# A change to a kernel

A Trainium2 kernel in raw Bass. Each change is traced through the code before it is run; then its result is given, and at the end why.

## The inputs

From the reference program:

~~~python
D_MODEL = 1024
BATCH = 1
SEQ = 256
DEPTH = 2
CHUNK = 64
N_META = 16
BLOCK = 128
N_MIXERS = 3
HEAD_DIM = 64
N_HEADS = D_MODEL // HEAD_DIM
N_KV_HEADS = 4
KV_GROUP = N_HEADS // N_KV_HEADS
KV_DIM = N_KV_HEADS * HEAD_DIM
WINDOW = 128
WINDOW_CHUNKS = WINDOW // CHUNK
ROPE_THETA = 10000.0
D_LRU = D_MODEL
LRU_BLOCK = 256
N_LRU_BLOCKS = D_LRU // LRU_BLOCK
CONV_WIDTH = 4
LRU_C = 8.0
D_FF = 2816
RMS_EPS = 1e-6
N_SB = len(range(0, DEPTH, N_MIXERS))
N_SWA = len(range(1, DEPTH, N_MIXERS))
N_LRU = len(range(2, DEPTH, N_MIXERS))
kernel_name = "hybrid_chunk_causal_sb_swa_rglru_macaron"
_drawn_inputs = setup_inputs
def setup_inputs(seed: int = 0) -> dict:
    key = jax.random.key(seed)
    ks = jax.random.split(key, 20)
    def nrm(k, shape, fan_in):
        return jax.random.normal(k, shape, jnp.float32) * fan_in ** -0.5
    u = jax.random.uniform(ks[18], (N_LRU, D_LRU), jnp.float32, minval=0.9, maxval=0.999)
    a_base = u ** (1.0 / LRU_C)
    lru_lambda = jnp.log(a_base) - jnp.log1p(-a_base)
    return {
        "x": jax.random.normal(ks[0], (BATCH, SEQ, D_MODEL), jnp.float32),
        "meta_tokens": jax.random.normal(ks[1], (N_META, D_MODEL), jnp.float32),
        "norm_g": 1.0 + 0.05 * jax.random.normal(ks[2], (DEPTH, 6, D_MODEL), jnp.float32),
        "ffn_w_gate": nrm(ks[3], (DEPTH, 2, D_MODEL, D_FF), D_MODEL),
        "ffn_w_up": nrm(ks[4], (DEPTH, 2, D_MODEL, D_FF), D_MODEL),
        "ffn_w_down": nrm(ks[5], (DEPTH, 2, D_FF, D_MODEL), D_FF),
        "sb_w_in": nrm(ks[6], (N_SB, D_MODEL, 3 * D_MODEL), D_MODEL),
        "sb_w_out": nrm(ks[7], (N_SB, D_MODEL, D_MODEL), D_MODEL),
        "swa_w_in": nrm(ks[8], (N_SWA, D_MODEL, D_MODEL + 2 * KV_DIM), D_MODEL),
        "swa_sinks": 0.5 * jax.random.normal(ks[9], (N_SWA, N_HEADS), jnp.float32),
        "swa_w_out": nrm(ks[10], (N_SWA, D_MODEL, D_MODEL), D_MODEL),
        "lru_w_in": nrm(ks[11], (N_LRU, D_MODEL, 2 * D_LRU), D_MODEL),
        "lru_conv_w": nrm(ks[12], (N_LRU, CONV_WIDTH, D_LRU), CONV_WIDTH),
        "lru_conv_b": 0.01 * jax.random.normal(ks[13], (N_LRU, D_LRU), jnp.float32),
        "lru_w_a": nrm(ks[14], (N_LRU, N_LRU_BLOCKS, LRU_BLOCK, LRU_BLOCK), LRU_BLOCK),
        "lru_b_a": 0.01 * jax.random.normal(ks[15], (N_LRU, D_LRU), jnp.float32),
        "lru_w_x": nrm(ks[16], (N_LRU, N_LRU_BLOCKS, LRU_BLOCK, LRU_BLOCK), LRU_BLOCK),
        "lru_b_x": 0.01 * jax.random.normal(ks[17], (N_LRU, D_LRU), jnp.float32),
        "lru_lambda": lru_lambda,
        "lru_w_out": nrm(ks[19], (N_LRU, D_LRU, D_MODEL), D_LRU),
    }
def setup_inputs(seed=0):
    import zlib
    import numpy as np
    out = dict(_drawn_inputs(seed))
    spreads = {}
    factors = {'swa_sinks': 8.0}
    for name, (base, spread) in spreads.items():
        noise = np.random.default_rng([zlib.crc32(name.encode()), seed]).standard_normal(out[name].shape)
        drawn = base * np.exp(spread * noise) if base else spread * noise
        out[name] = __import__('jax').numpy.asarray(drawn.astype(out[name].dtype))
    for name, factor in factors.items():
        out[name] = (out[name] * factor).astype(out[name].dtype)
    return out
~~~

## The kernel

This version passes the check below. Parts that the changes do not touch are left out, as marked.

~~~python
from contextlib import ExitStack
import numpy as np
import concourse.bass as bass
from concourse import mybir
P = 128
D = 1024
KT = D // P
SEQ = 256
META = 16
L = META + SEQ
DEPTH = 2
FF = 2816
HD = 64
NH = D // HD
# ... lines 15 to 21 left out
PW = 2048
RAW_SLOTS = 2
SLOTS = 4
HALF = PW // 2
SB_KEY = [0, 128, L - P]
SB_Q0 = [0, 128, 256]
SB_COL = [16, 288, 0]
SB_W = 432
SB_PAD = P - 16
SW_TOKENS = [list(range(144)), list(range(META)) + list(range(80, L))]
SW_RUNS = [(0, 0, 144), (144, 0, META), (160, 80, 192)]
SW_KEYS = [len(t) for t in SW_TOKENS]
SW_COL = [0, 144]
SW_W = 352
SW_WIN = [(0, 0, 0), (0, 16, 112), (1, 0, 0), (1, 80, 48)]
SWA_PANELS = [4, 0, 1, 2, 3, 5]
SW_EXP, SW_LAG = 5, 8
CONST = {}
_at = 0
for _n, _w in (("ident", P), ("ones", P), ("mask_sb", SB_W), ("tri", P), ("mask_sw", SW_W),
               ("rot", P), ("cos", L), ("sin", L)):
# ... lines 43 to 49 stand in the diff
ACT = mybir.ActivationFunctionType
AX = mybir.AxisListType
class Sub:
    def __init__(self, u, kind, g0, n_in, n_out, t_in, t_out):
        self.u, self.kind, self.g0, self.n_in, self.n_out = u, kind, g0, n_in, n_out
        self.layer, self.part = u // 3, u % 3
        self.pre = (self.layer * 6 + 2 * self.part) * KT
        self.post = self.pre + KT
        self.t_in, self.t_out = t_in, t_out
        self.factor = 1.0 if self.part == 1 else 0.5
        self.g_out = g0 + n_in
        self.end = g0 + n_in + n_out
def plan():
    subs, g = [], 0
    for u, (kind, n_in, n_out) in enumerate([("ffn", 22, 11), ("sb", 12, 4), ("ffn", 22, 11),
                                             ("ffn", 22, 11), ("swa", 6, 4), ("ffn", 22, 11)]):
        subs.append(Sub(u, kind, g, n_in, n_out, META if u == 5 else 0, META if u >= 4 else 0))
        g += n_in + n_out
    return subs, g
SUBS, PANELS = plan()
BANK_IN = [(0, 1), (2, 3), (4, 5), (6, 7)]
BANK_OUT = [4, 5, 6, 7, 0, 1, 2, 3]
# ... lines 72 to 81 stand in the diff
            return ctx.enter_context(nc.sbuf_tensor(name, shape, dt))
        def sem(name):
            return ctx.enter_context(nc.semaphore(name))
        ps = ctx.enter_context(nc.psum_tensor("ps", [P, 8, 512], F32))
        const = sb("const", [P, CONST_W])
        raw = sb("raw", [P, RAW_SLOTS, PW])
        w_hi = sb("w_hi", [P, SLOTS, PW], F32R)
        w_lo = sb("w_lo", [P, SLOTS, PW], F32R)
        xT = sb("xT", [P, KT, L])
        y_hi = sb("y_hi", [P, KT, L], F32R)
        y_lo = sb("y_lo", [P, KT, L], F32R)
        fT = sb("fT", [P, KT, L])
        sq = sb("sq", [P, KT, L])
        gains = sb("gains", [P, DEPTH * 6 * KT])
        sinks = sb("sinks", [P, NH])
        rms_inv = sb("rms_inv", [P, L])
        pre_ms = sb("pre_ms", [P, L])
        pre_ln = sb("pre_ln", [P, L])
        eps_ms = sb("eps_ms", [P, L])
# ... lines 101 to 108 stand in the diff
            h_hi = ffn_sb("h_hi", [P, FF // P, L], F32R)
            h_lo = ffn_sb("h_lo", [P, FF // P, L], F32R)
            act = ffn_sb("act", [P, 2, 2, L])
            hid = ffn_sb("hid", [P, 2, 2, L])
        with ExitStack() as over:
            def mix_sb(name, shape, dt=F32):
                return over.enter_context(nc.sbuf_tensor(name, shape, dt))
            qkv = mix_sb("qkv", [P, 3 * KT, L])
            v_tok = mix_sb("v_tok", [P, 3, D])
# ... lines 118 to 137 left out
            inv = swa_sb("inv", [P, 2, 2, GROUP])
        def cst(name, rows=P, a=0, b=None):
            lo, hi = CONST[name]
# ... lines 141 to 161 stand in the diff
        hh_ready = sem("hh_ready")
        hl_ready = sem("hl_ready")
        f_done = sem("f_done")
# ... lines 165 to 173 left out
        x_ready = sem("x_ready")
# ... lines 175 to 210 left out
        stat = sem("stat")
        den_ready = sem("den_ready")
        inv_ready = sem("inv_ready")
        snk_sum = sem("snk_sum")
        snk_exp = sem("snk_exp")
# ... lines 216 to 224 stand in the diff
        def steps(eng, n, body):
            if n >= 8:
                with eng.Fori(0, n // 4) as it:
                    for i in range(4):
                        body(i, it)
                rest = range(n // 4 * 4, n)
            else:
                rest = range(n)
            for i in rest:
                body(i, 0)
        def n_split(t):
            return min(t.n_out - 1, PANELS - t.g_out - SLOTS)
# ... lines 237 to 291 stand in the diff
            nc.gpsimd.memset(sp[:, :, 0:SB_PAD], 0.0).then_inc(pad_zero, 1)
            nc.gpsimd.memset(w[:, :, 0:SB_PAD], 0.0).then_inc(pad_zero, 1)
            pool.wait_ge(const_in_sem, 16)
            for b in range(5):
# ... lines 296 to 300 left out
                nc.gpsimd.tensor_tensor(rot_c[:], qkv[:, 2 * b:2 * b + 2, :],
                                        spread(cst("cos"), 2, 0), ALU.mult).then_inc(rc_ready, 1)
                if b == 2:
                    pool.wait_ge(proj_drained, drained_before[4] + 6)
                    pool.wait_ge(win_zero, 1)
                    for n, (c, k0, zero) in enumerate(SW_WIN):
                        tokens = SW_TOKENS[c][k0 + zero:k0 + P]
                        cut = [i for i in range(len(tokens)) if i == 0 or tokens[i] != tokens[i - 1] + 1] + [len(tokens)]
                        for i0, i1 in zip(cut, cut[1:]):
                            cp = nc.gpsimd.tensor_copy(v_win[:, :, n, zero + i0:zero + i1],
                                                       qkv[:, 10:12, tokens[i0]:tokens[i0] + i1 - i0])
                        cp.then_inc(win_ready, 1)
        @block.scalar
        def _(a):
# ... lines 315 to 334 stand in the diff
                    nc.scalar.activation(fT[:, 4 * c:4 * c + 4, t0:L], xT[:, 4 * c:4 * c + 4, t0:L],
                                         ACT.Square).then_inc(x_sq, 1)
                conv_hi(SUBS[b].g0 + 3)
                a.wait_ge(pre_var, b + 1)
                nc.scalar.activation(pre_ln[:, t0:L], pre_ms[:, t0:L], ACT.Ln).then_inc(pre_log, 1)
                a.wait_ge(pre_log, b + 1)
# ... lines 341 to 356 stand in the diff
                    base = pairs_before[t.u]
                    def in_step(i, it):
                        conv_hi(t.g0 + i + 4, it)
# ... lines 360 to 364 left out
                        else:
                            a.wait_ge(h_ready, base + j + 1 + 2 * it)
                            nc.scalar.copy(h_hi[:, bass.ds(2 * j + 4 * it, 2), t.t_in:L],
                                           hid[:, j % 2, :, t.t_in:L]).then_inc(hh_ready, 1)
                    steps(a, 22, in_step)
                elif t.kind == "sb":
# ... lines 371 to 373 left out
                    for n in range(0, 6, 2):
                        a.wait_ge(v_turned, n + 1)
                        nc.scalar.copy(v_tok[:, n // 2, 0:512], ps[:, 2 + n, :]).then_inc(v_saved_a, 1)
                    for st in range(NH + 5):
# ... lines 378 to 387 left out
                        if st >= 5 and (st - 5) % 2 == 1:
                            q = (st - 5) // 2
                            a.wait_ge(o_done, 2 * q + 2)
                            nc.scalar.copy(y_hi[:, q, :], ps[:, 4 + q % 2, 0:L]).then_inc(oh_ready, 1)
                    conv_hi(t.g_out + 3)
                else:
# ... lines 394 to 414 left out
                    def save_o(q):
                        a.wait_ge(o_done, NH + 2 * q + 2)
                        nc.scalar.copy(y_hi[:, q, META:L], ps[:, 6 + q % 2, 0:256]).then_inc(oh_ready, 1)
                    for st in range(NH + SW_LAG + 3):
                        h = st - SW_LAG
                        if 0 <= h < NH:
                            a.wait_ge(pt_done, h + 1)
                            if h >= 2:
                                a.wait_ge(o_done, NH + h - 1)
                            nc.scalar.copy(p_t[:, h % 2], ps[:, 4 + h % 2, :]).then_inc(pt_saved, 1)
# ... lines 425 to 440 left out
                def save_f(n):
                    b0 = BANK_OUT[2 * n]
                    nc.scalar.copy(fT[:, 2 * n:2 * n + 2, t0:L], ps[:, b0:b0 + 2, t0:L]).then_inc(f_saved, 1)
                for n in range(3):
                    a.wait_ge(f_done, KT * k + 2 * n + 2)
                    b0 = BANK_OUT[2 * n]
                    nc.scalar.activation(sq[:, 2 * n:2 * n + 2, t0:L], ps[:, b0:b0 + 2, t0:L], ACT.Square)\
# ... lines 448 to 450 left out
                for d in range(6, 8):
                    a.wait_ge(f_done, KT * k + d + 1)
                    nc.scalar.activation(sq[:, d, t0:L], ps[:, BANK_OUT[d], t0:L], ACT.Square).then_inc(f_sq, 1)
                save_f(2)
                a.wait_ge(post_sum, k + 1)
                nc.scalar.activation(post_ln[:, t0:L], ps[:, BANK_POST, t0:L], ACT.Ln,
                                     scale=t.factor ** -2 / D).then_inc(post_log, 1)
                a.wait_ge(post_log, k + 1)
# ... lines 459 to 468 stand in the diff
                if g >= PANELS:
                    return
                for c in range(2):
                    part = slice(c * HALF, (c + 1) * HALF)
                    v.wait_ge(hi_ready, 2 * g + c + 1 + 8 * it)
                    nc.vector.tensor_tensor(w_lo[:, g % SLOTS, part], raw[:, g % RAW_SLOTS, part],
                                            w_hi[:, g % SLOTS, part].bitcast(F32), ALU.subtract).then_inc(lo_ready, 1)
            def y_low(b, d):
                t0 = SUBS[b].t_in
                v.wait_ge(yh_ready, KT * b + d + 1)
                nc.vector.scalar_tensor_tensor(
                    out=y_lo[:, d, t0:L], in0=xT[:, d, t0:L],
                    scalar=gains[:, SUBS[b].pre + d:SUBS[b].pre + d + 1],
                    in1=y_hi[:, d, t0:L].bitcast(F32), op0=ALU.mult, op1=ALU.subtract).then_inc(yl_ready, 1)
            def pre_norm(b):
# ... lines 484 to 486 left out
                for n, m in enumerate((4, 2, 1)):
                    nc.vector.tensor_tensor(fT[:, 0:m, t0:L], fT[:, 0:m, t0:L], fT[:, m:2 * m, t0:L],
                                            ALU.add).then_inc(x_acc, 1)
                    v.wait_ge(x_acc, 3 * b + n + 1)
                conv_lo(t.g0 + 3)
                v.wait_ge(pre_sum, b + 1)
                nc.vector.tensor_scalar(pre_ms[:, t0:L], ps[:, BANK_PRE, t0:L], 1.0 / D, EPS,
                                        ALU.mult, ALU.add).then_inc(pre_var, 1)
                v.wait_ge(pre_var, b + 1)
                nc.vector.tensor_scalar(eps_ms[:, t0:L], pre_ms[:, t0:L], EPS, None, ALU.mult).then_inc(eps_ready, 1)
# ... lines 497 to 510 stand in the diff
            for t in SUBS:
                if t.kind == "ffn":
                    base = pairs_before[t.u]
                    t0 = t.t_in
                    def in_step(i, it):
                        j = i // 2
                        b0 = BANK_IN[i % 4][0]
                        v.wait_ge(panel_done, t.g0 + i + 1 + 4 * it)
# ... lines 519 to 534 left out
                else:
# ... lines 536 to 545 left out
                    def drain(i, it):
                        b0 = BANK_IN[i % 4][0]
                        v.wait_ge(panel_done, t.g0 + i + 1 + 4 * it)
                        nc.vector.tensor_tensor(qkv[:, bass.ds(2 * i + 8 * it, 2), :], ps[:, b0:b0 + 2, 0:L],
                                                spread(rms_inv, 2, 0), ALU.mult).then_inc(proj_drained, 1)
                        if t.kind == "swa" and i == 3:
                            v.wait_ge(const_in_sem, 16)
# ... lines 553 to 561 left out
                    steps(v, 8 if t.kind == "sb" else 0, drain)
                    for i in range(8 if t.kind == "sb" else 0, t.n_in):
                        drain(i, 0)
                if t.kind == "sb":
                    v.wait_ge(const_in_sem, 16)
# ... lines 567 to 605 left out
                elif t.kind == "swa":
                    v.wait_ge(const_in_sem, 16)
                    def mask_scores(h):
# ... lines 609 to 612 left out
                        nc.vector.scalar_tensor_tensor(out=s[:, gq % 3, h % GROUP], in0=ps[:, h % 4, 0:SW_W],
                                                       scalar=SCALE, in1=cst("mask_sw"), op0=ALU.mult,
                                                       op1=ALU.add).then_inc(s_ready, 1)
                    def maxima(gq, half):
                        q, hs = gq % 2, slice(2 * half, 2 * half + 2)
                        v.wait_ge(s_ready, GROUP * gq + 2 * half + 2)
                        for c in range(2):
                            nc.vector.tensor_reduce(top[:, q, c, hs],
                                                    s[:, gq % 3, hs, SW_COL[c]:SW_COL[c] + SW_KEYS[c]],
# ... lines 622 to 627 stand in the diff
                        v.wait_ge(stat, 5 * gq + 5)
                        nc.vector.tensor_scalar(neg[:, q], top[:, q], -1.0, None, ALU.mult).then_inc(top_ready, 1)
                        v.wait_ge(top_ready, gq + 1)
                        nc.vector.tensor_tensor(snk[:, q], neg[:, q], sk, ALU.add).then_inc(snk_sum, 1)
                    def normalise(gq, half):
                        q, hs = gq % 2, slice(2 * half, 2 * half + 2)
                        v.wait_ge(snk_exp, gq + 1)
                        v.wait_ge(p_exp, 8 * gq + 4 * half + 4)
                        nc.vector.tensor_tensor(den[:, q, :, hs], tot[:, q, :, hs], snk[:, q, :, hs], ALU.add)\
                            .then_inc(den_ready, 1)
                        v.wait_ge(den_ready, 2 * gq + half + 1)
                        nc.vector.reciprocal(inv[:, q, :, hs], den[:, q, :, hs]).then_inc(inv_ready, 1)
                        v.wait_ge(inv_ready, 2 * gq + half + 1)
# ... lines 641 to 645 left out
                    def save_o(q):
                        v.wait_ge(oh_ready, 8 + q + 1)
                        nc.vector.tensor_tensor(y_lo[:, q, META:L], ps[:, 6 + q % 2, 0:256],
                                                y_hi[:, q, META:L].bitcast(F32), ALU.subtract).then_inc(ol_ready, 1)
# ... lines 650 to 674 left out
                if t.kind == "ffn":
                    nc.vector.scalar_tensor_tensor(out=sq[:, 0, t0:L], in0=eps_ms[:, t0:L], scalar=float(KT),
                                                   in1=sq[:, 0, t0:L], op0=ALU.mult, op1=ALU.add).then_inc(f_acc, 1)
# ... lines 678 to 682 left out
                nc.vector.tensor_tensor(sq[:, 0:2, t0:L], sq[:, 0:2, t0:L], sq[:, 4:6, t0:L],
                                        ALU.add).then_inc(f_acc, 1)
                v.wait_ge(f_acc, 4 * k + 3)
                nc.vector.tensor_tensor(sq[:, 0, t0:L], sq[:, 0, t0:L], sq[:, 1, t0:L], ALU.add).then_inc(f_acc, 1)
                for d in range(6, 8):
                    v.wait_ge(f_sq, 5 * k + d - 2)
                    nc.vector.tensor_copy(fT[:, d, t0:L], ps[:, BANK_OUT[d], t0:L]).then_inc(f_saved2, 1)
                v.wait_ge(post_ready, k + 1)
                v.wait_ge(f_saved, 3 * k + 3)
                v.wait_ge(f_saved2, 2 * k + 2)
# ... lines 693 to 699 stand in the diff
                for d in range(KT):
                    if d > 0:
                        u_of(d + 1)
                    v.wait_ge(u_ready, KT * k + d + 1)
                    nc.vector.scalar_tensor_tensor(out=xT[:, d, t0:L], in0=scaled[:, d % 2, t0:L],
                                                   scalar=gains[:, t.post + d:t.post + d + 1],
                                                   in1=xT[:, d, t0:L], op0=ALU.mult,
                                                   op1=ALU.add).then_inc(x_ready, 1)
# ... lines 708 to 714 stand in the diff
                        u_of(1)
                    elif t.u < 5:
                        y_low(t.u + 1, d - 1)
# ... lines 718 to 727 stand in the diff
                pc = slice(col, col + P)
# ... lines 729 to 749 stand in the diff
                for k in range(KT):
                    if k == KT - 1 and t.u:
                        pe.wait_ge(x_acc, 3 * t.u + 3)
# ... lines 753 to 760 stand in the diff
                            if k in (0, 4):
                                pe.wait_ge(lo_ready, 2 * g + 1 + k // 4)
# ... lines 763 to 769 left out
                        pe.wait_ge(yl_ready, KT * t.u + k + 1)
# ... lines 771 to 776 left out
                    else:
                        pe.wait_ge(yl_ready, KT * t.u + k + 1)
                        for i in range(head):
                            g = t.g0 + i
                            for c in range(2):
                                mm = three(ps[:, BANK_IN[i][c], t0:L], g % SLOTS, 256 * k + P * c,
                                           y_hi[:, k, t0:L], y_lo[:, k, t0:L], False, True)
                            mm.then_inc(panel_done, 1)
                def in_panel(i, it):
                    g = t.g0 + i
                    pe.wait_ge(lo_ready, 2 * g + 2 + 8 * it)
# ... lines 788 to 796 left out
                    for c in range(2):
                        for k in range(KT):
                            mm = three(ps[:, BANK_IN[i % 4][c], t0:L], g % SLOTS, 256 * k + P * c,
                                       y_hi[:, k, t0:L], y_lo[:, k, t0:L], k == 0, k == KT - 1)
                    mm.then_inc(panel_done, 1)
                def rotate(b):
                    if b == 0:
                        pe.wait_ge(const_in_sem, 16)
# ... lines 805 to 807 left out
                    for c in range(2):
                        mm = nc.tensor.matmul(ps[:, ROT_BANK[b] + c, 0:L], cst("rot"), qkv[:, 2 * b + c, :],
                                              start=True, stop=True)
                    mm.then_inc(rot_done, 1)
# ... lines 812 to 817 stand in the diff
                in_panel(3, 0)
                if t.kind == "swa":
# ... lines 820 to 824 left out
                else:
                    steps(pe, t.n_in - 4, lambda i, it: in_panel(i + 4, it))
                if t.kind == "sb":
                    qd = drained_before[t.u]
                    def scores(h):
# ... lines 830 to 832 left out
                        for n in (2, 0, 1):
                            k0, width = SB_KEY[n], max(L - SB_Q0[n], P)
                            queries = qkv[r, h // 2:h // 2 + 2, :].rearrange("p a t -> p (a t)")
                            mm = nc.tensor.matmul(ps[:, h % 2, SB_COL[n]:SB_COL[n] + width],
                                                  qkv[r, KT + h // 2, k0:k0 + P],
                                                  queries[:, SB_Q0[n]:SB_Q0[n] + width], start=True, stop=True)
                        mm.then_inc(z_done, 1)
                    def running_sums(h):
# ... lines 841 to 846 left out
                        for n, m in ((2, 2), (0, 0), (0, 1), (0, 2), (1, 1), (1, 2)):
                            at, src = SB_COL[n] + SB_Q0[m] - SB_Q0[n], SB_PAD + SB_COL[m]
                            back = SB_PAD if m == 2 and n < 2 else 0
                            width = max(L - SB_Q0[m], P) - back
                            mm = nc.tensor.matmul(ps[:, 2 + h % 2, at - back:at + width],
# ... lines 852 to 854 left out
                        mm.then_inc(c_done, 1)
                    def values(h):
# ... lines 857 to 864 left out
                        for n in range(3):
                            back = SB_PAD if n == 2 else 0
                            src = SB_PAD + SB_COL[n]
                            mm = nc.tensor.matmul(ps[r, 4 + q % 2, SB_Q0[n] - back:L],
# ... lines 869 to 871 left out
                        mm.then_inc(o_done, 1)
                    pe.wait_ge(const_in_sem, 16)
# ... lines 874 to 877 left out
                    for n in range(6):
                        for c in range(4):
                            mm = nc.tensor.transpose(
                                ps[:, 2 + n, P * c:P * c + P],
                                qkv[:, 2 * KT + 4 * (n % 2) + c, SB_KEY[n // 2]:SB_KEY[n // 2] + P], cst("ident"))
                        mm.then_inc(v_turned, 1)
# ... lines 884 to 890 left out
                elif t.kind == "swa":
                    def scores(h):
# ... lines 893 to 899 left out
                        for c in range(2):
                            mm = nc.tensor.matmul(ps[:, h % 4, SW_COL[c]:SW_COL[c] + SW_KEYS[c]],
                                                  qkv[r, 2 + h // 2, META + P * c:META + P * c + P],
                                                  kd[r, kv, SW_COL[c]:SW_COL[c] + SW_KEYS[c]], start=True, stop=True)
                        mm.then_inc(s_done, 1)
                    def turn(h):
# ... lines 906 to 911 left out
                        for n, (c, k0, _) in enumerate(SW_WIN):
                            mm = nc.tensor.transpose(ps[:, 4 + h % 2, P * n:P * n + P],
                                                     pr[:, SW_COL[c] + k0:SW_COL[c] + k0 + P], cst("ident"))
                        mm.then_inc(pt_done, 1)
                    def values(h):
# ... lines 917 to 924 left out
                        for n, (c, _, zero) in enumerate(SW_WIN):
                            mm = nc.tensor.matmul(ps[r, 6 + q % 2, P * c:P * c + P], vt[:, n, vc],
                                                  p_t[:, h % 2, P * n:P * n + P], start=(zero == 0),
                                                  stop=(zero > 0))
                        mm.then_inc(o_done, 1)
                    def turn_v():
                        pe.wait_ge(win_ready, 4)
                        pe.wait_ge(rs_ready, 4)
                        for n in range(4):
                            for c in range(2):
                                at = 256 * (n % 2) + P * c
                                mm = nc.tensor.transpose(ps[:, 6 + n // 2, at:at + P], v_win[:, c, n, :], cst("ident"))
                            if n % 2:
                                mm.then_inc(v_turned, 1)
# ... lines 939 to 952 left out
                def out_panel(i, it, first=False, last=False):
                    g = t.g_out + i
                    pe.wait_ge(lo_ready, 2 * g + 2 + 8 * it)
                    if t.kind == "ffn":
                        pe.wait_ge(hl_ready, pairs_before[t.u] + i + 1 + 4 * it)
                    elif first:
                        pe.wait_ge(ol_ready, 8 if t.kind == "sb" else 16)
                    for d in range(KT):
                        if first and t.kind == "ffn" and d % 2 == 0:
                            pe.wait_ge((gate_ready, h_ready)[d // 2 % 2], pairs_before[t.u] + 10 + d // 4)
                        for c in range(2):
                            mm = three(ps[:, BANK_OUT[d], t0:L], g % SLOTS, D * c + P * d,
                                       src_hi[:, 2 * i + c + 8 * it, t0:L], src_lo[:, 2 * i + c + 8 * it, t0:L],
                                       first and c == 0, last and c == 1)
                        if last:
                            mm.then_inc(f_done, 1)
                    if last:
                        post_sums()
                    else:
                        mm.then_inc(panel_done, 1)
                def post_sums():
                    pe.wait_ge(f_saved, 3 * t.u + 2)
                    for d in (6, 7, 0):
# ... lines 976 to 979 left out
                        mm = nc.tensor.matmul(ps[:, BANK_POST, t0:L], cst("ones"), sq[:, d, t0:L],
                                              start=(d == 6), stop=(d == 0))
                        if d == 6:
                            mm.then_inc(panel_done, 1)
                    mm.then_inc(post_sum, 1)
# ... lines 985 to 1000 stand in the diff
        lo, hi = CONST[name]
        return c[:, lo:hi]
    p = np.arange(P)
    for n in range(3):
        q = np.arange(SB_Q0[n], L)
        key = SB_KEY[n] + p
        seen = (key[:, None] < q[None, :]) & (key[:, None] >= (256 if n == 2 else 0))
        part("mask_sb")[:, SB_COL[n]:SB_COL[n] + len(q)] = np.where(seen, 0, HIDDEN)
    part("tri")[:] = p[:, None] >= p[None, :]
    part("ident")[:] = np.eye(P)
    part("ones")[:] = 1
    for n in range(2):
        key = np.array(SW_TOKENS[n])
        key_chunk = np.where(key < META, -1, (key - META) // CHUNK)
        own = (2 * n + p // CHUNK)[:, None]
        seen = (key_chunk == -1) | ((key_chunk >= own - 1) & (key_chunk <= own))
        part("mask_sw")[:, SW_COL[n]:SW_COL[n] + len(key)] = np.where(seen, 0, HIDDEN)
    first = p % HD < HD // 2
    part("rot")[np.where(first, p + HD // 2, p - HD // 2), p] = np.where(first, -1, 1)
    freq = np.float32(THETA) ** (-np.arange(HD // 2, dtype=np.float32) / np.float32(HD // 2))
    angle = np.arange(L, dtype=np.float32)[None, :] * freq[p % (HD // 2)][:, None]
# ... lines 1022 to 1043 stand in the diff
~~~

## The check

Each version is built for the chip and then run in the instruction-level simulator with its race detector on. The run must end, and the outputs must be finite and agree with the reference within bounds. A version can fail by a data race, a semaphore race, a deadlock, NaN or inf, wrong values, a read of memory that it has not written, or a refusal by the build. The simulator fills memory that was never written with NaN and refuses most reads of bytes that still belong to an earlier tile. The race detector takes semaphore waits and drains, with what follows from them, as order. Queue order serves between TensorE's matmuls and transposes, except in the row-tile case below; on another engine it does not order a compute instruction's write after an earlier compute instruction's read, whatever the distance. It also counts as data races, when nothing orders them, two engines on one PSUM bank and 32-partition quadrant, reads included; two matmuls from different row tiles of one tiling mode into one bank and quadrant; and two Pool instructions in which different Q7 cores both read or both write the same 16 partitions, the cores being counted from each operand's start partition. A wait on an engine's compute instruction covers its earlier compute instructions. Most reads of SBUF or PSUM bytes last written under another tensor's name are refused, padding included.

## Change 1, to the kernel above

~~~diff
--- before.py
+++ after.py
@@ -43,7 +43,6 @@
     CONST[_n] = (_at, _at + _w)
     _at += _w
 CONST_W = _at
-FEW = 2 * P
 F32 = mybir.dt.float32
 F32R = mybir.dt.float32r
 ALU = mybir.AluOpType
@@ -72,10 +71,8 @@
 BANK_POST, BANK_PRE = 6, 7
 ROT_BANK = [4, 6, 4, 6, 4]
 ROPE_AT = {4: 3, 6: 4}
-OUT_PARTS = [(0, 0), (1, 0), (0, 1), (1, 1)]
 HEAD = 3
-def build(nc, x_in, meta_in, norm_g, w_gate, w_up, w_down, sb_w_in, sb_w_out,
-          swa_w_in, swa_sinks, swa_w_out, const_in, out):
+def build(nc, x_in, gains_in, sinks_in, panels_in, const_in, out):
     ctx = ExitStack()
     with ctx:
         def sb(name, shape, dt=F32):
@@ -101,8 +98,6 @@
         post_ln = sb("post_ln", [P, L])
         post_f = sb("post_f", [P, L])
         scaled = sb("scaled", [P, 2, L])
-        g_rows = sb("g_rows", [DEPTH * 6 * KT, P])
-        s_row = sb("s_row", [1, NH])
         with ExitStack() as over:
             def ffn_sb(name, shape, dt=F32):
                 return over.enter_context(nc.sbuf_tensor(name, shape, dt))
@@ -141,21 +136,15 @@
             return const[0:rows, lo + a:(hi if b is None else lo + b)]
         def spread(ap, n, t0):
             return ap[:, t0:L].unsqueeze(1).broadcast_to([P, n, L - t0])
-        def x_rows(t):
-            return t[:].rearrange("p a b -> p (a b)")[:, 0:2 * D].rearrange("p (a n) -> p a n", a=2)
-        def meta_rows(t):
-            return t[0:META].rearrange("p a b -> p (a b)")[:, 0:D]
-        few_landed = sem("few_landed")
         const_in_sem = sem("const_landed")
-        x_landed = sem("x_landed")
+        x_landed = [sem(f"x_landed{i}") for i in range(2)]
+        first_landed = sem("first_landed")
         small_landed = sem("small_landed")
+        sinks_landed = sem("sinks_landed")
         raw_landed = [sem(f"raw_landed{i}") for i in range(RAW_SLOTS)]
         hi_ready = sem("hi_ready")
         lo_ready = sem("lo_ready")
         panel_done = sem("panel_done")
-        small_T = sem("small_T")
-        small_ready = sem("small_ready")
-        x_turned = sem("x_turned")
         gate_ready = sem("gate_ready")
         silu_ready = sem("silu_ready")
         h_ready = sem("h_ready")
@@ -216,9 +205,6 @@
         p_ready = sem("p_ready")
         pt_done = sem("pt_done")
         pt_saved = sem("pt_saved")
-        out_turned = sem("out_turned")
-        out_a = sem("out_a")
-        out_d = sem("out_d")
         out_stored = sem("out_stored")
         pairs_before = [11 * sum(1 for t in SUBS[:u] if t.kind == "ffn") for u in range(7)]
         drained_before = [sum(t.n_in for t in SUBS[:u] if t.kind != "ffn") for u in range(7)]
@@ -237,55 +223,24 @@
         block = ctx.enter_context(nc.Block())
         @block.sync
         def _(sp_eng):
-            sp_eng.dma_start(x_rows(sq), x_in.rearrange("(a p) d -> p a d", p=P)).then_inc(x_landed, 16)
-            def load(g, more, src):
-                if g >= RAW_SLOTS:
-                    sp_eng.wait_ge(lo_ready, 2 * (g - RAW_SLOTS + 1) + 2 * more)
-                sp_eng.dma_start(raw[:, g % RAW_SLOTS, :].rearrange("p (k n) -> p k n", n=src.shape[-1]), src)\
-                      .then_inc(raw_landed[g % RAW_SLOTS], 16)
-            def columns(wt, i):
-                return wt.rearrange("(k p) n -> p k n", p=P)[:, :, bass.ds(256 * i, 256)]
-            def rows(wt, i):
-                return wt.rearrange("(r c p) n -> p r c n", c=2, p=P)[:, bass.ds(i, 1)].rearrange(
-                    "p r c n -> p (r c) n")
-            def pairs(lo, n, body):
-                with sp_eng.Fori(0, n // 2) as it:
-                    for c in range(2):
-                        body(lo + c, 2 * it, 2 * it + c)
-                if n % 2:
-                    body(lo + n - 1, 0, n - 1)
-            for t in SUBS:
-                if t.kind == "ffn":
-                    j = t.part // 2
-                    if t.u == 0:
-                        load(0, 0, columns(w_gate[0, 0], 0))
-                        sp_eng.wait_ge(small_landed, 32)
-                        load(1, 0, columns(w_up[0, 0], 0))
-                        with sp_eng.Fori(1, 11) as it:
-                            load(2, 2 * it - 2, columns(w_gate[0, 0], it))
-                            load(3, 2 * it - 2, columns(w_up[0, 0], it))
-                    else:
-                        with sp_eng.Fori(0, 11) as it:
-                            load(t.g0, 2 * it, columns(w_gate[t.layer, j], it))
-                            load(t.g0 + 1, 2 * it, columns(w_up[t.layer, j], it))
-                    pairs(t.g_out, 11, lambda g, more, i: load(g, more, rows(w_down[t.layer, j], i)))
-                else:
-                    w_in, w_out = (sb_w_in[0], sb_w_out[0]) if t.kind == "sb" else (swa_w_in[0], swa_w_out[0])
-                    if t.kind == "sb":
-                        pairs(t.g0, t.n_in, lambda g, more, i: load(g, more, columns(w_in, i)))
-                    else:
-                        for i in range(t.n_in):
-                            load(t.g0 + i, 0, columns(w_in, SWA_PANELS[i]))
-                    pairs(t.g_out, t.n_out, lambda g, more, i: load(g, more, rows(w_out, i)))
-            out_v = out.rearrange("(a p) d -> a p d", p=P)
-            for n, (a, half) in enumerate(OUT_PARTS):
-                if n < 3:
-                    sp_eng.wait_ge(out_a, n + 1)
-                else:
-                    sp_eng.wait_ge(out_d, 1)
-                sp_eng.dma_start(out_v[a, :, 512 * half:512 * half + 512],
-                                 x_rows(sq)[:, a, 512 * half:512 * half + 512]).then_inc(out_stored, 16)
-            sp_eng.wait_ge(out_stored, 64)
+            def panel(g):
+                return panels_in[g:g + 1].rearrange("g p n -> (g p) n")
+            sp_eng.dma_start(raw[:, 0, 0:HALF], panel(0)[:, 0:HALF]).then_inc(first_landed, 16)
+            sp_eng.dma_start(xT[:, 0:4, :], x_in[:, 0:4, :]).then_inc(x_landed[0], 16)
+            sp_eng.dma_start(raw[:, 0, HALF:PW], panel(0)[:, HALF:PW]).then_inc(raw_landed[0], 16)
+            sp_eng.dma_start(xT[:, 4:KT, :], x_in[:, 4:KT, :]).then_inc(x_landed[1], 16)
+            sp_eng.dma_start(raw[:, 1, :], panel(1)).then_inc(raw_landed[1], 16)
+            def load(g, it):
+                sp_eng.wait_ge(lo_ready, 2 * (g - RAW_SLOTS + 1) + 4 * it)
+                src = panels_in[bass.ds(2 * it + g, 1)].rearrange("g p n -> (g p) n")
+                sp_eng.dma_start(raw[:, g % RAW_SLOTS, :], src).then_inc(raw_landed[g % RAW_SLOTS], 16)
+            with sp_eng.Fori(0, PANELS // 2 - 1) as it:
+                for c in range(2):
+                    load(2 + c, it)
+            for d in range(KT):
+                sp_eng.wait_ge(x_ready, KT * 5 + d + 1)
+                sp_eng.dma_start(out[:, d, :], xT[:, d, META:L]).then_inc(out_stored, 16)
+            sp_eng.wait_ge(out_stored, 16 * KT)
         @block.gpsimd
         def _(pool):
             pool.wait_ge(proj_drained, 1)
@@ -315,20 +270,25 @@
             def conv_hi(g, it=0):
                 if g >= PANELS:
                     return
-                a.wait_ge(raw_landed[g % RAW_SLOTS], 16 * (g // RAW_SLOTS + 1) + 32 * it)
+                if g >= 1:
+                    a.wait_ge(raw_landed[g % RAW_SLOTS], 16 * (g // RAW_SLOTS + 1) + 32 * it)
                 if g >= SLOTS:
                     a.wait_ge(panel_done, g - SLOTS + 1 + 4 * it)
                 for c in range(2):
+                    if g == 0 and c == 1:
+                        a.wait_ge(raw_landed[0], 16)
                     part = slice(c * HALF, (c + 1) * HALF)
                     nc.scalar.copy(w_hi[:, g % SLOTS, part], raw[:, g % RAW_SLOTS, part]).then_inc(hi_ready, 1)
             def split_y(b):
                 t0 = SUBS[b].t_in
                 for d in range(0 if b == 0 else 1, KT):
-                    a.wait_ge(x_ready, KT * b + d + 1)
+                    if b == 0:
+                        a.wait_ge(x_landed[d // 4], 16)
+                    else:
+                        a.wait_ge(x_ready, KT * (b - 1) + d + 1)
                     nc.scalar.activation(y_hi[:, d, t0:L], xT[:, d, t0:L], ACT.Copy,
                                          scale=gains[:, SUBS[b].pre + d:SUBS[b].pre + d + 1]).then_inc(yh_ready, 1)
                 if b == 0:
-                    a.dma_start(const[:, FEW:CONST_W], const_in[:, FEW:CONST_W]).then_inc(const_in_sem, 16)
                     conv_hi(1)
                     conv_hi(2)
                 for c in range(2):
@@ -341,16 +301,13 @@
                 nc.scalar.activation(rms_inv[:, t0:L], pre_ln[:, t0:L], ACT.Exp, scale=-0.5).then_inc(rms_ready, 1)
                 if SUBS[b].kind == "ffn":
                     nc.scalar.preload_act_table_set("silu_and_others")
-            a.dma_start(const[:, 0:FEW], const_in[:, 0:FEW]).then_inc(few_landed, 16)
-            a.dma_start(meta_rows(fT), meta_in).then_inc(x_landed, 16)
-            a.dma_start(g_rows[:], norm_g.rearrange("l n (k p) -> (l n k) p", p=P)).then_inc(small_landed, 16)
-            a.dma_start(s_row[:], swa_sinks).then_inc(small_landed, 16)
+            a.dma_start(gains[:], gains_in).then_inc(small_landed, 16)
+            a.dma_start(const[:], const_in).then_inc(const_in_sem, 16)
+            a.dma_start(sinks[:], sinks_in).then_inc(sinks_landed, 16)
             nc.scalar.preload_act_table_set("natural_log_exp_and_others")
+            a.wait_ge(first_landed, 16)
             conv_hi(0)
-            a.wait_ge(small_T, 1)
-            nc.scalar.copy(gains[:], ps[:, 7, 288:288 + 96]).then_inc(small_ready, 1)
-            nc.scalar.copy(sinks[:], ps[:, 7, 384:384 + NH]).then_inc(small_ready, 1)
-            a.wait_ge(small_ready, 2)
+            a.wait_ge(small_landed, 16)
             split_y(0)
             for t in SUBS:
                 if t.kind == "ffn":
@@ -459,10 +416,6 @@
                 nc.scalar.activation(post_f[:, t0:L], post_ln[:, t0:L], ACT.Exp, scale=-0.5).then_inc(post_ready, 1)
                 if t.u < 5:
                     split_y(t.u + 1)
-                else:
-                    for n, (c, half) in enumerate(OUT_PARTS[:3]):
-                        a.wait_ge(out_turned, n + 1)
-                        nc.scalar.copy(x_rows(sq)[:, c, 512 * half:512 * half + 512], ps[:, n, :]).then_inc(out_a, 1)
         @block.vector
         def _(v):
             def conv_lo(g, it=0):
@@ -497,14 +450,10 @@
                 v.wait_ge(eps_ready, b + 1)
                 v.wait_ge(rms_ready, b + 1)
             conv_lo(0)
+            v.wait_ge(small_landed, 16)
             for d in range(KT):
-                v.wait_ge(x_turned, d + 1)
-                nc.vector.tensor_copy(xT[:, d, :], ps[:, d, 0:L]).then_inc(x_ready, 1)
-                if d == 0:
-                    v.wait_ge(small_ready, 2)
-                else:
-                    y_low(0, d - 1)
-            y_low(0, KT - 1)
+                v.wait_ge(x_landed[d // 4], 16)
+                y_low(0, d)
             conv_lo(1)
             conv_lo(2)
             pre_norm(0)
@@ -622,6 +571,7 @@
                                                     AX.X, ALU.max).then_inc(stat, 1)
                     def sink_maxima(gq):
                         q = gq % 2
+                        v.wait_ge(sinks_landed, 16)
                         v.wait_ge(stat, 5 * gq + 4)
                         sk = sinks[:, GROUP * gq:GROUP * gq + GROUP].unsqueeze(1).broadcast_to([P, 2, GROUP])
                         nc.vector.tensor_tensor(top[:, q], top[:, q], sk, ALU.max).then_inc(stat, 1)
@@ -693,7 +643,7 @@
                 def u_of(d):
                     if d < KT:
                         if d >= 2:
-                            v.wait_ge(x_ready, KT * (k + 1) + d - 1)
+                            v.wait_ge(x_ready, KT * k + d - 1)
                         nc.vector.tensor_tensor(scaled[:, d % 2, t0:L], fT[:, d, t0:L], post_f[:, t0:L],
                                                 ALU.mult).then_inc(u_ready, 1)
                 u_of(0)
@@ -708,7 +658,7 @@
                     if d == 0:
                         if t.u < 5:
                             b = t.u + 1
-                            v.wait_ge(x_ready, KT * b + 1)
+                            v.wait_ge(x_ready, KT * (b - 1) + 1)
                             nc.vector.tensor_scalar(y_hi[:, 0, SUBS[b].t_in:L], xT[:, 0, SUBS[b].t_in:L],
                                                     gains[:, SUBS[b].pre:SUBS[b].pre + 1], None,
                                                     ALU.mult).then_inc(yh_ready, 1)
@@ -718,10 +668,6 @@
                 if t.u < 5:
                     y_low(t.u + 1, KT - 1)
                     pre_norm(t.u + 1)
-                else:
-                    c, half = OUT_PARTS[3]
-                    v.wait_ge(out_turned, 4)
-                    nc.vector.tensor_copy(x_rows(sq)[:, c, 512 * half:512 * half + 512], ps[:, 3, :]).then_inc(out_d, 1)
         @block.tensor
         def _(pe):
             def three(dst, slot, col, yh, yl, first, last):
@@ -729,21 +675,6 @@
                 nc.tensor.matmul(dst, w_lo[:, slot, pc], yh, start=first, stop=False)
                 nc.tensor.matmul(dst, w_hi[:, slot, pc], yh, start=False, stop=False)
                 return nc.tensor.matmul(dst, w_hi[:, slot, pc], yl, start=False, stop=last)
-            pe.wait_ge(few_landed, 16)
-            pe.wait_ge(x_landed, 32)
-            for d in range(KT):
-                if d == 2:
-                    pe.wait_ge(small_landed, 32)
-                    nc.tensor.transpose(ps[:, 7, 288:288 + 96], g_rows[:], cst("ident", 96, 0, 96))
-                    nc.tensor.matmul(ps[:, 7, 384:384 + NH], cst("ones", 1), s_row[:], start=True, stop=True)\
-                        .then_inc(small_T, 1)
-                if d == 7:
-                    pe.wait_ge(small_ready, 2)
-                nc.tensor.transpose(ps[:, d, 0:META], meta_rows(fT)[:, P * d:P * d + P], cst("ident", META, 0, META))
-                for c in range(2):
-                    mm = nc.tensor.transpose(ps[:, d, META + P * c:META + P * c + P],
-                                             x_rows(sq)[:, c, P * d:P * d + P], cst("ident"))
-                mm.then_inc(x_turned, 1)
             for t in SUBS:
                 t0 = t.t_in
                 head = HEAD if t.u else 1
@@ -753,8 +684,6 @@
                         nc.tensor.matmul(ps[:, BANK_PRE, t0:L], cst("ones"), fT[:, 0, t0:L],
                                          start=True, stop=True).then_inc(pre_sum, 1)
                     pe.wait_ge(yh_ready, KT * t.u + k + 1)
-                    if t.u == 0 and k == 0:
-                        pe.wait_ge(x_ready, 2)
                     if k < KT - 1:
                         for i in range(head):
                             g = t.g0 + i
@@ -812,6 +741,7 @@
                 for i in range(head, 3):
                     in_panel(i, 0)
                 if t.u == 0:
+                    pe.wait_ge(const_in_sem, 16)
                     pe.wait_ge(x_acc, 3)
                     nc.tensor.matmul(ps[:, BANK_PRE, t0:L], cst("ones"), fT[:, 0, t0:L],
                                      start=True, stop=True).then_inc(pre_sum, 1)
@@ -985,16 +915,6 @@
                 out_panel(0, 0, first=True)
                 steps(pe, t.n_out - 2, lambda i, it: out_panel(i + 1, it))
                 out_panel(t.n_out - 1, 0, last=True)
-            for d in range(KT):
-                pe.wait_ge(x_ready, KT * 6 + d + 1)
-                for n, (a, half) in enumerate(OUT_PARTS):
-                    if half == d // 4:
-                        mm = nc.tensor.transpose(ps[:, n, P * (d % 4):P * (d % 4) + P],
-                                                 xT[:, d, META + P * a:META + P * a + P], cst("ident"))
-                        if d % 4 == 3:
-                            mm.then_inc(out_turned, 1)
-_INS = ["x", "meta_tokens", "norm_g", "ffn_w_gate", "ffn_w_up", "ffn_w_down", "sb_w_in", "sb_w_out",
-        "swa_w_in", "swa_sinks", "swa_w_out"]
 def constants():
     c = np.zeros((P, CONST_W), np.float32)
     def part(name):
@@ -1022,22 +942,45 @@
     part("cos")[:] = np.cos(angle)
     part("sin")[:] = np.sin(angle)
     return c
+def columns(wt):
+    k, n = wt.shape
+    return wt.reshape(k // P, P, n // 256, 256).transpose(2, 1, 0, 3).reshape(n // 256, P, PW)
+def rows(wt):
+    k, n = wt.shape
+    return wt.reshape(k // 256, 2, P, n).transpose(0, 2, 1, 3).reshape(k // 256, P, PW)
+def panels(inputs):
+    parts = []
+    for t in SUBS:
+        if t.kind == "ffn":
+            j = t.part // 2
+            gate, up = columns(inputs["ffn_w_gate"][t.layer, j]), columns(inputs["ffn_w_up"][t.layer, j])
+            parts.append(np.stack([gate, up], axis=1).reshape(2 * len(gate), P, PW))
+            parts.append(rows(inputs["ffn_w_down"][t.layer, j]))
+        elif t.kind == "sb":
+            parts += [columns(inputs["sb_w_in"][0]), rows(inputs["sb_w_out"][0])]
+        else:
+            parts += [columns(inputs["swa_w_in"][0])[SWA_PANELS], rows(inputs["swa_w_out"][0])]
+    return np.ascontiguousarray(np.concatenate(parts))
 def kernel(**inputs):
     import numpy as _np
     import concourse.bacc as _bacc
     from concourse import mybir as _mybir
     from concourse.bass_utils import run_bass_kernel_spmd as _run
     nc = _bacc.Bacc("TRN2", target_bir_lowering=False, num_devices=1)
+    given = {name: _np.asarray(a) for name, a in inputs.items()}
+    tokens = _np.concatenate([given["meta_tokens"], given["x"][0]])
+    laid = {
+        "x": _np.ascontiguousarray(tokens.T.reshape(KT, P, L).transpose(1, 0, 2)),
+        "gains": _np.ascontiguousarray(given["norm_g"].reshape(DEPTH * 6 * KT, P).T),
+        "sinks": _np.ascontiguousarray(_np.broadcast_to(given["swa_sinks"], (P, NH))),
+        "panels": panels(given),
+        "const": constants(),
+    }
     arrays, args = {}, []
-    for name in _INS:
-        a = _np.ascontiguousarray(inputs[name])
+    for name, a in laid.items():
         arrays[f"in_{name}_dram"] = a
         args.append(nc.dram_tensor(f"in_{name}_dram", a.shape, _mybir.dt.from_np(a.dtype), kind="ExternalInput").ap())
-    c = constants()
-    arrays["const_dram"] = c
-    args.append(nc.dram_tensor("const_dram", c.shape, F32, kind="ExternalInput").ap())
-    args.append(nc.dram_tensor("out_0_dram", (1, SEQ, D), F32, kind="ExternalOutput").ap())
-    x, *rest, out = args
-    build(nc, x.rearrange("b s d -> (b s) d"), *rest, out.rearrange("b s d -> (b s) d"))
+    args.append(nc.dram_tensor("out_0_dram", (P, KT, SEQ), F32, kind="ExternalOutput").ap())
+    build(nc, *args)
     r = _run(nc, [arrays], core_ids=[0])
-    return r.results[0]["out_0_dram"]
+    return _np.ascontiguousarray(r.results[0]["out_0_dram"].transpose(2, 1, 0).reshape(1, SEQ, D))
~~~

### Trace

1. The diff, hunk by hunk, in order.
   - `FEW` and `OUT_PARTS` go; `build` takes `x_in, gains_in, sinks_in, panels_in, const_in, out`.
   - Tiles `g_rows`, `s_row` and the views `x_rows(sq)`, `meta_rows(fT)` go.
   - Semaphores: `few_landed`, `small_T`, `small_ready`, `x_turned`, `out_turned`, `out_a`, `out_d` go; `x_landed` becomes two; `first_landed` and `sinks_landed` come.
   - SP: five prologue loads, one `Fori` over panels, eight output stores from `xT`.
   - ACT: `conv_hi(0)` in halves, `split_y` waits renumbered, three DMAs at the start, output copies gone.
   - DVE: the drain of transposed x into `xT` goes, `x_ready` counts drop by 8, a sinks wait comes, the final copy goes.
   - PE: input and output transposes go, the `x_ready` 2 wait goes, a `const_in_sem` wait comes.
   - Host: `columns`, `rows`, `panels`, the laid inputs, the output transpose.

2. Panel count and loop. Sub totals are 33+16+33+33+10+33 = 158. Panels 0 and 1 come from the prologue; `Fori(0, PANELS // 2 - 1)` makes 78 trips of two, 156 more. Trip 0 loads 2 and 3, trip 38 loads 78 and 79, trip 77 loads 156 and 157. The index `2 * it + g` never passes 157, and parity matches the slot `g % RAW_SLOTS`.

3. Does the load overwrite a raw slot too early? The wait is `2 * (g - RAW_SLOTS + 1) + 4 * it`. Panel 2: 2. Panel 3: 4. Panel 4 (g=2, it=1): 6. Panel 157 (g=3, it=77): 312. Each equals two low halves for every panel through two before it (panel 155 ends at 2·156 = 312). `conv_lo` increments after reading raw, and it waited on `hi_ready`, which follows ACT's read. Both readers are finished.

4. Landing counts. `raw_landed[0]` gets 16 from panel 0's second half only, because its first half counts on `first_landed`. `conv_hi(2)` waits 16·2 = 32, `conv_hi(1)` waits 16 on `raw_landed[1]`, panel 156 waits 16·79. The Trainium skill's DMA page warns that two DMAs in flight on one semaphore can satisfy a wait early. Panel 2's DMA waits for `lo_ready` 2, which follows `hi_ready` 2, which follows `raw_landed[0]` at 16, so only one is in flight at a time.

5. First half of panel 0: `a.wait_ge(first_landed, 16)` precedes the c=0 copy, and `if g == 0 and c == 1: a.wait_ge(raw_landed[0], 16)` precedes c=1. DVE reads raw only after the matching `hi_ready`, so it inherits both landings.

6. Who writes `xT` before its first read? DMAs fill chunks 0:4 and 4:8. ACT's `split_y(0)` waits `x_landed[d // 4]`, and so does DVE before `y_low(0, d)`. ACT's Squares follow the d=7 wait. DVE's later in-place update of `xT` at u=0 waits for `f_saved` 3 from ACT, after those Squares.

7. Who writes `gains`, `sinks` and `const`? `gains` is waited on through `small_landed` 16 by ACT before `split_y(0)` and by DVE after `conv_lo(0)`. `sinks` is waited on in `sink_maxima` before `sk`, and later DVE uses follow it. `const` is now one DMA. PE's first use at u=0 is `cst("ones")` in the pre-sum, right after the added `pe.wait_ge(const_in_sem, 16)`; the `ones` matmul inside the k loop runs only for `t.u` nonzero. DVE, Pool and the rotation have their own waits.

8. `x_ready` renumbering. The old 8 increments from the drains are gone, so sub k brings the count from 8k to 8k+8. `u_of(d)` reuses `scaled[:, d % 2]` after update d−2, count 8k+(d−2)+1 = 8k+d−1, as written. For b=1, DVE waits 1 before `y_hi[0]`, and ACT at d=1 waits 8·0+2. For b=5, d=7: 40. The stores wait 41 to 48, the last sub's own increments. No printed line keeps the old offset.

9. Can `yh_ready` be met by the wrong engine's increment? DVE adds the d=0 increment before its d=1 update of `xT`, and ACT's d=1 work waits for that update's `x_ready`. A wait on an engine's compute instruction covers its earlier compute instructions, so the count stays ordered.

10. Waits lost with the PE prologue. `few_landed` is replaced as in step 7. `x_ready` 2 guarded banks 0 and 1 against DVE's drain of the transposes; with neither present, bank 0/1 has no other user at that moment. Bank 7's small transposes and ACT's copies also vanish, so the pre-sum there has no earlier reader. Panel 0's start flags lie in left-out lines that the change does not touch.

11. Could anything have relied on the old bytes in `sq`, `fT` or bank 7? At u=0, t0 is 0, so ACT's Squares fill `fT[:, 0:8]`, and `sq` is filled chunk by chunk before the sums. The printed score reads are covered: widths 0:128, 16:288, 288:432 make the 432 columns for sb, and 144+208 = 352 for swa. No printed read touches bank 7 columns 288:400 unwritten.

12. Start-up order, as a deadlock question. ACT: `conv_hi(0)`, y_hi 0..7, `conv_hi(1)`, `conv_hi(2)`, Squares, `conv_hi(3)`, then `pre_var`. DVE: `conv_lo(0)`, `y_low` 0..7, `conv_lo(1)`, `conv_lo(2)`, pre-norm sums, `conv_lo(3)`, then `pre_sum`. `conv_hi(2)` needs load 2, which needs `lo_ready` 2 from DVE's first work. `conv_hi(3)` needs `lo_ready` 4, before DVE's Square sums. PE's panels 1 and 2 need `lo_ready` 4 and 6, then x_acc 3, then it gives `pre_sum`. No cycle appears.

13. Output. Each store reads `xT[:, d, META:L]`, 256 columns, into `out[:, d, :]`; DVE is then writing only later chunks. The final wait, 16·8 = 128, counts all eight stores.

14. Host layout. `columns` gives [panel, p, k, 256] and `rows` gives [panel, p, c, n], the arrangements the old `rearrange` calls read. Gate and up interleave as 22 panels; swa takes `[4,0,1,2,3,5]`. Gains: row l·48+n·8+k transposed to [128, 96], matching `pre`. x: meta rows first, then [p, k, 272]. Output transposed (2,1,0) gives token, then k·128+p. All agree with the former values.

15. Legality and space. All new DMAs are fp32 between DRAM and SBUF, with contiguous runs and 128 partitions outermost. Tiles shrink by 576 bytes per partition; semaphores fall by seven and rise by three. Merging a dynamic axis of size one in `rearrange` follows the same style as the removed `rows` slice, with strides that merge exactly.

16. Weighing. No suspicion led to a failure. The riskiest new access is the SP store of `xT` beside DVE's updates, closed by `sp_eng.wait_ge(x_ready, KT * 5 + d + 1)`; next is the split panel 0, closed by the c == 1 wait. What remains is left-out lines. The forecast is that the version passes.

Verdict before the run: it passes the check (chance of passing: 91 in 100).

### Result

The version passed the check. It also gave the right result on a Trainium2 chip.

## Why change 1 passed

A near version failed with a data race:

~~~text
RaceCondition: Single-core race (core 0)
READ(sinks) without proper synchronization with prior op WRITE(sinks) that updates sinks_landed to 16, but this READ only waited on sinks_landed >= 0. The prior op is SDMA packets on HWDGE queue of Activation (qActDynamicHW) engines 0,1,2,3,4,5,6,7,8,9,10,11,12,13,14,15 (#2 on engine 0).
Prior Instruction I-137 : ACT DMACopy out=[dt.float32@sinks_set:[[16, 128], [1, 16]]] in=[dt.float32@in_sinks_dram_set:[[16, 128], [1, 16]]] queue=qActDynamicHW mode=Copy oob_is_err=True cce_op=AluOpType.bypass single_packet=False ant_dge_precooked=True  update:S[sinks_landed]+=16
[cut]
~~~

From that version to this one:

~~~diff
--- before.py
+++ after.py
@@ -44,5 +44,4 @@
     _at += _w
 CONST_W = _at
-FEW = 2 * P
 F32 = mybir.dt.float32
 F32R = mybir.dt.float32r
@@ -73,5 +72,4 @@
 ROT_BANK = [4, 6, 4, 6, 4]
 ROPE_AT = {4: 3, 6: 4}
-OUT_PARTS = [(0, 0), (1, 0), (0, 1), (1, 1)]
 HEAD = 3
 def build(nc, x_in, gains_in, sinks_in, panels_in, const_in, out):
@@ -574,4 +572,5 @@
                     def sink_maxima(gq):
                         q = gq % 2
+                        v.wait_ge(sinks_landed, 16)
                         v.wait_ge(stat, 5 * gq + 4)
                         sk = sinks[:, GROUP * gq:GROUP * gq + GROUP].unsqueeze(1).broadcast_to([P, 2, GROUP])
~~~

The weak place is `sinks`. In the kernel before the change, DVE passed `v.wait_ge(small_ready, 2)` at its start, after ACT's copy had written `sinks` from PSUM. The change removes that copy and that wait, and a DMA on ACT's queue, `a.dma_start(sinks[:], sinks_in).then_inc(sinks_landed, 16)`, now writes the tile.

DVE's new start-up waits, `small_landed` and `x_landed`, count other DMAs. The DMA page of the Trainium skill says that a DMA's read is not ordered after an earlier DMA's write even through the same engine and queue; the ordering available after a write is that DMA's own semaphore at the full 16. So only `v.wait_ge(sinks_landed, 16)` at the top of `sink_maxima`, before `top` is combined with `sk`, orders the read.

The near version differs in that line and in two unused constants, `FEW` and `OUT_PARTS`. Its message names WRITE(sinks) by the ACT DMACopy and a READ that waited on `sinks_landed` only for 0. The printed part does not name the reader; likely it is the `tensor_tensor` with `sk`.

The other replaced waits hold: `first_landed` and `raw_landed[0]` for the halves of panel 0, `x_landed[d // 4]` for `xT`, `const_in_sem` before the first `ones` matmul, and the `x_ready` counts lowered by 8.

The trace in hindsight. Step 7 decided it: it asks who writes `sinks` and closes the read with the wait in `sink_maxima`, the line whose absence fails the near version. Step 16 ranks the output stores and the split panel as riskiest and leaves `sinks` out of its weighing.

The recounts agree: 158 panels, 78 trips, the last load waiting for 312, `x_ready` 41 to 48 for the stores, 576 bytes freed per partition.

Step 15 rested the size-one `rearrange` on likeness to the removed `rows`; the build's acceptance settles it. Step 10 left panel 0's start flags to unprinted lines, and steps 6 and 11 rely on partly unprinted bodies; the pass and the right result on the chip settle these for this run.

To carry over. When a tile's on-chip write is replaced by a DMA, check for every engine reading it what orders the read: a wait for that DMA's own semaphore at its full count does, and so does inheriting the landing through the increment of an engine that waited for it; waits on earlier DMAs of the same queue do not cover it.
